# A change to a kernel

A Trainium2 kernel in raw Bass. Each change is traced through the code before it is run; then its result is given, and at the end why.

## The inputs

From the reference program:

~~~python
D_MODEL = 1024
BATCH = 1
SEQ = 256
DEPTH = 2
SC_GROUPS = 8
SC_WIDTH = 512
SC_WIDTH_CONV = 3
CF_GROUPS = 8
CF_WIDTH = 512
CF_WIDTH_CONV = 31
EV_IN = 3 * SC_WIDTH + 2 * CF_WIDTH
EV_OUT_IN = SC_WIDTH + CF_WIDTH
LRU_HEADS = 8
LRU_WIDTH = 512
LRU_BLOCK = LRU_WIDTH // LRU_HEADS
LRU_CONV = 4
LRU_C = 8.0
DIL_PATTERNS = ((128, 1), (512, 4), (2048, 16))
N_DIL_GROUPS = len(DIL_PATTERNS)
DIL_HEADS = 4
DIL_HEAD_DIM = 64
DIL_OUT = DIL_HEADS * DIL_HEAD_DIM
DIL_QKV = N_DIL_GROUPS * DIL_OUT
ATTN_BLOCK = 128
OD_IN = 2 * LRU_WIDTH + 3 * DIL_QKV
OD_OUT_IN = LRU_WIDTH + DIL_OUT
D_FF = 2816
FFN_CONV = 3
N_EVEN = (DEPTH + 1) // 2
N_ODD = DEPTH // 2
EPS = 1e-6
MIX_WIDTH = D_MODEL
POOL_WIDTH = MIX_WIDTH // 2
POOL_WINDOWS = (2, 4, 8, 16)
POOL_GROUPS = len(POOL_WINDOWS)
POOL_GC = POOL_WIDTH // POOL_GROUPS
N_HEADS = 4
QK_NOPE = 128
QK_ROPE = 64
V_HEAD = 128
QK_HEAD = QK_NOPE + QK_ROPE
MLA_WIDTH = N_HEADS * V_HEAD
Q_LORA = 384
KV_LORA = 256
Q_BLOCK = 128
def setup_inputs(seed=0):
    out = dict(first_inputs(seed))
    for name, value in second_inputs(seed + 1).items():
        if name != "x":
            out[name + "_2"] = value
    return out
def setup_inputs(seed=0):
    import zlib
    import numpy as np
    out = dict(_drawn_inputs(seed))
    spreads = {}
    factors = {'ev_cf_conv_b': 4.728,
     'ev_cf_ln_b': 8.0,
     'od_lru_conv_b': 3.863,
     'od_lru_ba': 32.679,
     'od_lru_bx': 8.0,
     'od_q_norm_g': 8.0,
     'od_k_norm_g': 8.0,
     'ffn_conv_b': 8.0,
     'ada_b_2': 6.86,
     'ffn1_norm_2': 8.0,
     'mix_norm_2': 6.043,
     'pool_scale_2': 6.293,
     'q_a_norm_2': 8.0,
     'kv_a_norm_2': 8.0,
     'ffn2_norm_2': 8.0}
    for name, (base, spread) in spreads.items():
        noise = np.random.default_rng([zlib.crc32(name.encode()), seed]).standard_normal(out[name].shape)
        drawn = base * np.exp(spread * noise) if base else spread * noise
        out[name] = __import__('jax').numpy.asarray(drawn.astype(out[name].dtype))
    for name, factor in factors.items():
        out[name] = (out[name] * factor).astype(out[name].dtype)
    return out
~~~

## The kernel

This version passes the check below. Parts that the changes do not touch are left out, as marked.

~~~python
from contextlib import ExitStack
import concourse.bass as bass
from concourse import mybir
F32 = mybir.dt.float32
F32R = mybir.dt.float32r
BF16 = mybir.dt.bfloat16
I32 = mybir.dt.int32
ALU = mybir.AluOpType
ACT = mybir.ActivationFunctionType
AX = mybir.AxisListType
P = 128
D = 1024
S = 256
KD = D // P
# ... lines 15 to 18 left out
RW = S + 2
NB = S // P
RAW = 3
# ... lines 22 to 67 left out
    for e in order:
        for g in range(len(free)):
            if free[g] >= e[3]:
                break
        else:
            free.append(P)
            g = len(free) - 1
        cols[e[0]] = g * P + P - free[g]
        free[g] -= e[3]
    return cols, len(free), [P - f for f in free]
PCOL, NPG, PG_ROWS = place_params()
CONST = {}
# ... lines 80 to 86 stand in the diff
NCONST = const_layout()
NFIRST = 2 * P + 2
NSEL = 12 * 64
def constants():
    import numpy as np
    c = np.zeros((P, NCONST + NSEL), np.float32)
    def put(name, v):
        a, n = CONST[name]
        c[:v.shape[0], a:a + n] = v.reshape(v.shape[0], n)
    put("ident", np.eye(P, dtype=np.float32))
    q = np.arange(P)[:, None]
    k = np.arange(2 * P)[None, :]
    steps = P + q - k
    m = np.zeros((P, 3, 2 * P), np.float32)
    for g, (window, dil) in enumerate(((128, 1), (512, 4), (2048, 16))):
# ... lines 102 to 108 stand in the diff
    for i in range(12):
        c[i, NCONST + 64 * i:NCONST + 64 * (i + 1)] = 1.0
    put("heads", h)
    r = np.zeros((64, 64), np.float32)
    for i in range(32):
        r[i + 32, i] = -1.0
        r[i, i + 32] = 1.0
    rr = np.zeros((P, P), np.float32)
    rr[:64, :64] = rr[64:, 64:] = r
    put("rot", rr)
    put("krdup", np.concatenate([np.eye(64), np.eye(64)], 1).astype(np.float32))
    put("krrot", np.concatenate([r, r], 1))
    e = np.zeros((P, 4, 16), np.float32)
    for g in range(4):
        w = 2 ** (g + 1)
        e[:, g] = (w / np.minimum(np.arange(16) + 1, w)).astype(np.float32)
    put("edge", e)
    inv = (np.float32(1.0) / np.power(np.float32(10000.0), np.arange(0, 64, 2, dtype=np.float32) / np.float32(64))).astype(np.float32)
    put("freq", np.tile(inv, 4)[:, None])
    pk = np.zeros((P, 7), np.float32)
    pk[:, 3] = 1.0
    put("pick", pk)
    put("eps", np.full((P, 1), EPS, np.float32))
    return c
class Steps:
    def __init__(self, eng, sem):
        self.eng, self.sem, self.n = eng, sem, 0
    def mark(self, ins):
        ins.then_inc(self.sem, 1)
# ... lines 138 to 141 left out
    def link(self, ins):
        self.wait(self.mark(ins))
# ... lines 144 to 171 left out
SUM_PARTS = {"fa0": 1, "w0": 1, "fa1": 1, "w1": 1}
NORMS = ["mix0", "ffn0", "mix1", "ffn1", "fa0", "w0", "fb0", "fa1", "w1", "fb1", "final"]
# ... lines 174 to 178 left out
ADA_GAP = {"od": 4, "fa0": 3, "w0": 4, "fa1": 3, "w1": 4}
AC_AT = {"ffn0": 0, "ffn1": 0, "fa0": 1536, "fb0": 0, "fa1": 1536}
ADA_FROM = dict(zip(ADA_GAP, ADA_SUMS))
# ... lines 182 to 188 left out
TWO_PI = 6.283185307179586
def two_pi_parts():
    import math
    parts, rest = [], TWO_PI
    for _ in range(3):
        e = math.floor(math.log2(rest)) - 7
        part = math.floor(rest / 2.0 ** e) * 2.0 ** e
        parts.append(part)
        rest -= part
    return parts + [rest]
def build(nc, A, const, out):
    ctx = ExitStack()
    with ctx:
        def sb(name, shape, dt=F32):
            return ctx.enter_context(nc.sbuf_tensor(name, shape, dt))
# ... lines 204 to 209 left out
        X = sb("X", [P, KD, S])
        HP = sb("HP", [P, KD, 2, S], F32R)
        HH, HL = HP[:, :, 0, :], HP[:, :, 1, :]
        T = sb("T", [P, KD, S])
# ... lines 214 to 224 left out
        BI = sb("BI", [P, 8])
        AR = sb("AR", [P, D])
        PR = sb("PR", [P, (NPG - 1) * P + PG_ROWS[-1]])
# ... lines 228 to 231 left out
        CA = sb("CA", [P, KD])
        SM = sb("SM", [P, 48])
# ... lines 234 to 236 left out
        RS = sb("RS", [P, 512])
# ... lines 238 to 240 left out
        PS = ctx.enter_context(nc.psum_tensor("PS", [P, 8, 512], F32))
        def bank(i, a=0, n=512, rows=slice(0, P)):
            return PS[rows, i, a:a + n]
        def banks(i, n):
            return PS[:, i:i + n, :].rearrange("p b c -> p (b c)")
        def cn(name, rows=P):
            a, n = CONST[name]
            return CN[0:rows, a:a + n]
# ... lines 249 to 252 left out
        def pairs(ap, w=S):
            return ap.rearrange("p (t s) -> p t s", s=w)
        def over(ap, n):
            return ap.unsqueeze(1).to_broadcast([ap.shape[0], n, ap.shape[1]])
        DG = WK[:, 1024:3072].rearrange("p (i c) -> p i c", c=P)
        pe_taps = [(t, k) for t in range(4) for k in range(DVE_TAPS, TAPS)]
        mask = cn("mask").rearrange("p (g k) -> p g k", g=3)
# ... lines 260 to 272 left out
        dv, av = sem("dv"), sem("av")
# ... lines 274 to 290 left out
        def ev(name):
            if name not in events:
                events[name] = sem("ev_" + name)
            return events[name]
# ... lines 295 to 339 left out
        def parts_of(n):
            c = UNIT_SIZE.get(n, UNIT)
            src = raw[:, n % RAW, 0:c]
            if n - U0["q_b0"] not in (0, 1) and n - U0["q_b1"] not in (0, 1):
                return [(lambda w: w[:, n % SPL, 0:c], src)]
            src = src.rearrange("p (k h c) -> p k h c", k=3, h=2)
# ... lines 346 to 351 left out
        def _(sp):
# ... lines 353 to 355 left out
            def load(n, src, view, off=0):
# ... lines 357 to 359 left out
                sp.dma_start(view(slot), src).then_inc(raw_in[n % RAW], 16)
# ... lines 361 to 401 left out
            for name, src, index, rows in param_rows():
# ... lines 403 to 406 left out
                dst = AR[r:r + rows, g * P:(g + 1) * P]
                if name in ("qng", "kng"):
                    for h in range(2):
                        sp.dma_start(dst[:, 64 * h:64 * h + 64], v.unsqueeze(0)).then_inc(par_in, 16)
# ... lines 411 to 413 left out
                sp.dma_start(dst, v.rearrange("(t p) -> t p", p=P)).then_inc(par_in, 16)
# ... lines 415 to 432 left out
            sp.dma_start(Z[:, 4096:4096 + D], A["final_norm_2"].unsqueeze(0).to_broadcast([P, D])).then_inc(ev("fin_in"), 16)
# ... lines 434 to 440 left out
        def _(pool):
# ... lines 442 to 463 left out
            for h in range(8):
                for W, src in ((PW, A["od_lru_wa"]), (PX, A["od_lru_wx"])):
                    s = 64 * (h % 2)
                    pool.dma_start(W[s:s + 64, h // 2, s:s + 64], src[0, h]).then_inc(aux_in[0], 16)
# ... lines 468 to 489 left out
        def _(pe):
            mm = pe.matmul
            H, F = (HH, HL), (FH, FL)
            def raw_unit(n, dst, shift, first=None, between=None, narrow=P):
# ... lines 494 to 498 left out
                parts = (range(6), range(6, KD)) if first and whole else (range(4), range(4, KD)) if first else (range(KD),)
                for part in parts:
                    if not whole and part[0]:
                        pe.wait_ge(split_done, n + 1)
                    for m in range(2):
                        for k in part:
                            if first and m == 0 and k % 2 == 0:
                                pe.wait_ge(hr_ready, v + k // 2 + 1)
                            for a in (0, 1):
                                mm(bank(dst + m, 0, width, slice(0, rows[m])), lhsT=w(a, k, m * P, rows[m]), rhs=XH[:, k, 0:width],
                                   start=k == 0 and a == 0, stop=False, skip_group_check=True)
                if first:
                    between()
                for part in parts:
                    for m in range(2):
                        for k in part:
                            if first and m == 0 and k % 2 == 0:
                                pe.wait_ge(lr_ready, v + k // 2 + 1)
                            last = mm(bank(dst + m, 0, S, slice(0, rows[m])), lhsT=w(0, k, m * P, rows[m]), rhs=XL[:, k, :],
                                      start=False, stop=k == KD - 1, skip_group_check=True)
                last.then_inc(w_used, 1)
            def product(dst, lhs, rhs, k_tiles, first=True, fill=None):
# ... lines 521 to 523 left out
                for i, (k, a, b) in enumerate(order):
                    if fill and k % 2 == 0 and a == 0:
                        pe.wait_ge((hh_ready, h_ready)[b], FILL[fill] + k // 2 + 1)
                    last = mm(dst, lhsT=lhs(a, k), rhs=rhs(b, k), start=first and i == 0,
                              stop=first and i == len(order) - 1, skip_group_check=not first)
                return last
            def paired(bk, lhs, k_tiles, fill=None):
                if fill:
                    for k in range(k_tiles):
                        if k % 2 == 0:
                            pe.wait_ge(hh_ready, FILL[fill] + k // 2 + 1)
                        for a in (0, 1):
                            mm(bank(bk, 0, S), lhsT=lhs(a, k), rhs=HH[:, k, :], start=k == 0 and a == 0, stop=False,
                               skip_group_check=True)
                    for k in range(k_tiles):
                        if k % 2 == 0:
                            pe.wait_ge(h_ready, FILL[fill] + k // 2 + 1)
                        last = mm(bank(bk, S, S), lhsT=lhs(0, k), rhs=HL[:, k, :], start=k == 0, stop=k == k_tiles - 1,
                                  skip_group_check=True)
                    return last
                for k in range(k_tiles):
                    mm(pairs(bank(bk)), lhsT=lhs(0, k), rhs=HP[:, k], start=k == 0, stop=False, skip_group_check=True)
                    last = mm(bank(bk, 0, S), lhsT=lhs(1, k), rhs=HH[:, k, :], start=False, stop=k == k_tiles - 1,
                              skip_group_check=True)
                return last
            def spin(n, bk=5):
                for _ in range(n):
                    mm(pairs(bank(bk), P), lhsT=ZB[:], rhs=over(ZB[:], 4), start=True, stop=True)
# ... lines 552 to 559 left out
            def ada_sum_rows(name, bk):
                n, at = ADA_GAP[name], AC_AT[ADA_FROM[name]]
# ... lines 562 to 564 left out
                for h in range(2):
                    for v in range(n):
                        last = mm(bank(bk + h, 0, 512, slice(0, 4)), lhsT=cn("pick")[:, 3 - v:7 - v],
                                  rhs=Z[:, at + v * D + 512 * h:at + v * D + 512 * h + 512], start=v == 0, stop=v == n - 1)
                last.then_inc(ada_rows, 1)
            def ada_turn(name, bk):
                pe.wait_ge(ada_taken, list(ADA_GAP).index(name) + 1)
                for t in range(KD):
                    last = pe.transpose(bank(bk, 4 * t, 4), AR[0:4, t * P:(t + 1) * P], cn("ident")[0:4, 0:4])
                last.then_inc(ada_used, 1)
            def norm(name):
                parts = (0, 4, 6) if name not in SUM_PARTS else (0, 4, 5, 6, 7)
                for i, t in enumerate(parts):
# ... lines 578 to 581 left out
                    last = mm(bank(7, 0, S), lhsT=cn("ones"), rhs=cols(WK, 0, KD)[:, t, :],
                              start=i == 0, stop=i == len(parts) - 1)
# ... lines 584 to 595 left out
            def half_unit(n, bk, fill, second, k_tiles=KD):
                w = weights(n, k_tiles)
                for m in range(2):
                    for k in range(4 * second, min(4 * second + 4, k_tiles)):
                        if m == 0 and k % 2 == 0:
                            pe.wait_ge(h_ready, FILL[fill] + k // 2 + 1)
                        for i, (a, b) in enumerate(((0, 0), (0, 1), (1, 0))):
                            last = mm(bank(bk, m * S, S), lhsT=w(a, k, m * P, P), rhs=H[b][:, k, :],
                                      start=m == 0 and k == 0 and i == 0, stop=False, skip_group_check=True)
                if second:
                    last.then_inc(w_used, 1)
            def turn_out(c):
                pe.wait_ge(x_ready, 4 * NORMS.index("final") + c + 1)
                for b in range(NB):
                    for t in (2 * c, 2 * c + 1):
                        last = pe.transpose(bank(4 + 2 * b + c // 2, (t % 4) * P, P), X[:, t, b * P:(b + 1) * P], cn("ident"))
                    if c % 2:
                        last.then_inc(ev("out_turned"), 1)
            def ffn(f, name):
# ... lines 615 to 621 left out
                def down(n, par, j, off=0, ends=False, begins=False):
# ... lines 623 to 625 left out
                    for m in range(KD):
                        for i, (k, a, b) in enumerate((k, a, b) for k in range(2) for a, b in ((0, 0), (0, 1), (1, 0))):
                            last = mm(bank(m // 2, (m % 2) * S, S), lhsT=w(a, k, m * P, P), rhs=rhs(b, k),
                                      start=begins and i == 0 and m % 2 == 0, stop=False, skip_group_check=True)
# ... lines 630 to 653 left out
                        pe.wait_ge(h_ready, FILL[name] + 4)
                    wide(n0 + 5 + 3 * b, 4, off)
                    pe.wait_ge(u_sum, j + fb)
                    wide(n0 + 6 + 3 * b, 6, off)
                    down(n0 + 7 + 3 * b, 1 - b % 2, j - 1, off)
                with pe.Fori(0, 4) as i:
                    for b in range(2):
                        block(2 * i + (b + 2), b, i)
                block(NFB - 1, 8)
                if name in ADA_GAP:
                    pe.wait_ge(g_sum, fb + NFB)
                    ada_turn(name, 4)
# ... lines 666 to 683 stand in the diff
                    pe.wait_ge(ev(st + "_probs"), l * R + r + 1)
                    if r and rd["pt"] == rounds[r - 1]["pt"]:
                        pe.wait_ge(ev(st + "_turned"), l * R + r)
                    flat = banks(rd["pt"], rd["ns"])
                    for c in range(rd["w"] * len(rd["heads"]) // P):
                        last = pe.transpose(flat[:, c * P:(c + 1) * P],
                                            WK[:, rd["S"] + c * P:rd["S"] + (c + 1) * P], cn("ident"))
                    last.then_inc(ev(st + "_pt"), 1)
                def values(r):
                    rd = rounds[r]
                    pe.wait_ge(ev(st + "_turned"), l * R + r + 1)
                    if r and rd["o"] == rounds[r - 1]["o"]:
                        pe.wait_ge(ev(st + "_taken"), l * R + r)
                    for dst, chain in rd["values"]:
                        for i, (v, c) in enumerate(chain):
# ... lines 699 to 705 stand in the diff
            pe.wait_ge(mixn_in, 16)
            pe.transpose(bank(4, 0, KD), AR[0:KD, 640:768], cn("ident")[0:KD, 0:KD]).then_inc(ev("mixn_turned"), 1)
            for i in range(4):
                pe.wait_ge(x_half[i // 2], 16)
                for m in range(2):
                    for b in range(NB):
                        last = pe.transpose(bank(i, m * S + b * P, P), Z[:, b * D + (2 * i + m) * P:][:, 0:P], cn("ident"))
                last.then_inc(ev("x_turned"), 1)
            spin(14)
            def turn_params():
                pe.wait_ge(const2_in, 16)
                pe.wait_ge(par_in, 16 * N_PAR)
                pe.wait_ge(root, 1)
                for g in range(NPG):
                    r = PG_ROWS[g]
                    last = pe.transpose(bank(6 + g // 4, (g % 4) * P, r), AR[0:r, g * P:(g + 1) * P], cn("ident")[0:r, 0:r])
# ... lines 722 to 736 left out
            for i, (t, k) in enumerate(pe_taps):
                pe.wait_ge(ev("cf_diag"), i + 1)
                mm(bank(4 + t // 2, (t % 2) * S, S), lhsT=DG[:, i % DIAGS, :], rhs=cols(Z, EV["U"], 4, 30 + S)[:, t, k:k + S],
                   start=k == DVE_TAPS, stop=k == TAPS - 1).then_inc(ev("cf_tap"), 1)
            pe.wait_ge(ev("cf_conv"), 2)
            for t in range(4):
                last = mm(bank(7, 0, S), lhsT=cn("ones"), rhs=cols(Z, 1144, 4)[:, t, :], start=t == 0, stop=t == 3)
            last.then_inc(ev("ln_sum"), 1)
            pe.wait_ge(ev("ln_sq"), 1)
            for t in range(4):
                last = mm(bank(7, 0, S), lhsT=cn("ones"), rhs=cols(WK, 0, 4)[:, t, :], start=t == 0, stop=t == 3)
# ... lines 748 to 753 left out
            def qk_stat(i):
                pe.wait_ge(z_out, 9 + 4 + i + 1)
                mm(bank(7, rows=slice(0, 12)), lhsT=cn("heads")[:, 10 - 2 * i:22 - 2 * i],
                   rhs=WK[:, (i % 2) * 512:(i % 2 + 1) * 512], start=i == 0, stop=i == 5).then_inc(ev("qk_stat"), 1)
            first_units(U0["od_in"], "mix1")
            for u in range(3, 13):
# ... lines 760 to 763 left out
                if u in (3, 4):
                    pe.wait_ge(aux_in[0], 16 * 16)
                    for t in (2 * u - 6, 2 * u - 5):
# ... lines 767 to 769 left out
                        mm(bank(4 + t % 2, 0, S), lhsT=PW[:, t, :], rhs=T[:, t, :], start=True, stop=True)
                        mm(bank(4 + t % 2, S, S), lhsT=PX[:, t, :], rhs=T[:, t, :], start=True,
                           stop=True).then_inc(ev("lru_gates"), 1)
                if u == 5:
                    ada_turn("od", 6)
                if 5 <= u <= 10:
                    qk_stat(u - 5)
                if u == 11:
                    pe.wait_ge(ev("lru_tanh"), 4)
                    pe.wait_ge(ada_out, ADA["od"] + ADA_GAP["od"])
                    pe.wait_ge(z_out, 20)
                    pe.wait_ge(sel_in, 16)
                    pe.wait_ge(ev("qk_r"), 1)
                    for i, b in enumerate(QK_BANK):
# ... lines 784 to 790 stand in the diff
            od = U0["od_out"]
            scores(0)
            half_unit(od, 6, "y_od", False, 6)
            scores(1)
            turn(0)
            scores(2)
            spin(3, 7)
            values(0)
            turn(1)
            pe.wait_ge(ev("dil_taken"), 1)
            spin(4, 7)
            values(1)
            turn(2)
            pe.wait_ge(ev("dil_taken"), 2)
            spin(4, 7)
            values(2)
# ... lines 807 to 810 left out
            for l in range(2):
# ... lines 812 to 816 left out
                for u in range(3, 5):
# ... lines 818 to 820 left out
                    if u == 3:
                        pe.wait_ge(ev("mq_sq"), 3 * l + 3)
                        for a, c, k in ((0, 0, 3), (3, S, 2)):
                            for t in range(k):
                                last = mm(bank(7, c, S), lhsT=cn("ones"), rhs=cols(WK, 0, 5)[:, a + t, :],
# ... lines 826 to 841 left out
                for h in range(QH):
                    last = product(bank(3 + h // 2, (h % 2) * S, S), lambda p, k: w(p, k, 256 * h, P),
                                   lambda p, k: H[p][:, 3 + k, :], 2)
                last.then_inc(ev("kn_full"), 1)
                pe.wait_ge(ev("q_out"), 3 * l + 3)
                mm(bank(6), lhsT=cn("rot"), rhs=Z[:, ML["QR"]:ML["QR"] + 512], start=True, stop=True)
                mm(bank(0, 0, S), lhsT=cn("krdup", 64), rhs=Z[0:64, ML["KX"]:ML["KX"] + S], start=True, stop=True)
                mm(bank(0, S, S), lhsT=cn("krrot", 64), rhs=Z[0:64, ML["KX"]:ML["KX"] + S], start=True,
                   stop=True).then_inc(ev("rot_full"), 1)
                ada_turn(f"w{l}", 2)
                for b in range(NB):
                    last = product(bank(5 + 2 * b), lambda p, k: H[p][:, 3 + k, b * P:(b + 1) * P],
# ... lines 854 to 861 stand in the diff
                pe.wait_ge(aux_in[1 + l], 16)
                pe.wait_ge(ev("pool_diff"), 4 * l + 4)
                for g in range(4):
                    last = mm(bank(6 + g // 2, (g % 2) * S, S), lhsT=PW[:, g, :],
                              rhs=cols(WK, 2176, 4)[:, g, :], start=True, stop=True)
# ... lines 867 to 872 stand in the diff
                values(0)
                half_unit(n0 + 1, 5, fill, False)
                turn(1)
                pe.wait_ge(ev("y_pool"), 4 * l + 4)
                spin(3, 7)
                values(1)
                half_unit(n0 + 2, 6, fill, False)
                for u in range(3):
                    half_unit(n0 + u, 4 + u, fill, True)
                project(n0 + 3, 7)
                ffn(3 + 2 * l, f"fb{l}")
            for c in range(1, 4):
                turn_out(c)
        @block.scalar
        def _(act):
# ... lines 888 to 890 left out
            act.dma_start(SIN[:].bitcast(I32), A["positions_2"].to_broadcast([P, S])).then_inc(pos_in, 16)
            def hi(n, off=0):
# ... lines 893 to 897 left out
                for dst, src in parts_of(n):
                    last = A_(dst(wh), src, ACT.Copy)
                last.then_inc(hi_done, 1)
            def raw(name, c, gain, shift=None, after=None):
# ... lines 902 to 904 left out
                if gain is not None:
                    if shift is not None and c in (0, 2):
                        A_(XH[:, 2 * c:2 * c + 4, S:RW], SH[:, shift, 2 * c:2 * c + 4, :], ACT.Copy)
                    for t in (2 * c, 2 * c + 1):
                        last = A_(XH[:, t, 0:S], X[:, t, :], ACT.Copy, scale=gain(t))
                    last.then_inc(hr_ready, 1)
                for i in {0: (0,), 1: (1,), 2: (), 3: (2, 3)}[c]:
                    A_(cols(WK, 0, KD)[:, 2 * i:2 * i + 2, :], X[:, 2 * i:2 * i + 2, :], ACT.Square).then_inc(sq_ready, 1)
# ... lines 913 to 915 left out
            def norm(name, shift=None, deferred=None):
# ... lines 917 to 920 left out
                A_(RT[:, 0:S], bank(7, 0, S), ACT.Sqrt, scale=1.0 / D, bias=cn("eps")).then_inc(root, 1)
                def half(i):
                    for c in (i, i + 1):
# ... lines 924 to 926 left out
                        else:
                            for t in (2 * c, 2 * c + 1):
                                last = A_(HH[:, t, :], T[:, t, :], ACT.Identity, bias=MOD[:, shift + t:shift + t + 1])
# ... lines 930 to 940 left out
            def ffn(f, chain):
                n0, fb, conv = U0[FFNS[f]], f * NFB, f < 2
                def part(j, par, ng, nu, nd, off=0, mid=None):
                    C = WK[:, par * 512:(par + 1) * 512]
                    G = WK[:, 1024 + par * 512:1536 + par * 512]
                    E = WK[:, 2048 + par * 512:2560 + par * 512]
# ... lines 947 to 950 left out
                    if not start:
                        A_(pairs(E), PS[:, 4:6, S:], ACT.Copy).then_inc(g_copy, 1)
                    if conv:
                        act.wait_ge(g_sum, j + (fb + 1))
                        for m in range(2):
                            c = PCOL[f"fcw{f}"] + 2 * 22 + m
                            b = PCOL[f"fcb{f}"] + m
                            last = A_(C[:, m * S:(m + 1) * S], E[:, m * S:(m + 1) * S], ACT.Identity,
                                      scale=PR[:, bass.ds(2 * j + c, 1)], bias=PR[:, bass.ds(2 * j + b, 1)])
# ... lines 960 to 965 left out
                    if start and not conv:
                        for m in range(2):
                            last = A_(C[:, m * S:(m + 1) * S], C[:, m * S:(m + 1) * S], ACT.Silu,
                                      bias=BI[:, 4 * j + m:4 * j + m + 1])
# ... lines 970 to 975 left out
                    if not start:
                        A_(pairs(G), PS[:, 6:8, S:], ACT.Copy).then_inc(u_copy, 1)
# ... lines 978 to 981 left out
                    if isinstance(j, int) and j == 0:
                        A_(TF[0], pairs(G), ACT.Copy).then_inc(fh_ready, 1)
# ... lines 984 to 990 left out
                last = f == len(FFNS) - 1
                with act.Fori(0, 3 if last else 4) as i:
                    for b in range(2):
                        part(2 * i + (2 + b), b, n0 + 5 + 3 * b, n0 + 6 + 3 * b, n0 + 7 + 3 * b, i)
                for j in range(8 if last else 10, NFB):
                    part(j, j % 2, n0 - 1 + 3 * j, n0 + 3 * j, n0 + 1 + 3 * j)
            def softmax(st, l, rounds):
                R = len(rounds)
                def exps(r):
                    rd = rounds[r]
                    act.wait_ge(ev(st + "_max"), l * R + r + 1)
# ... lines 1002 to 1008 stand in the diff
                    rd = rounds[r]
                    act.wait_ge(ev(st + "_pt"), l * R + r + 1)
                    if r and rd["PT"] == rounds[r - 1]["PT"]:
                        act.wait_ge(ev(st + "_o"), l * R + r)
                    n = rd["w"] * len(rd["heads"])
                    A_(WK[:, rd["PT"]:rd["PT"] + n], banks(rd["pt"], rd["ns"])[:, 0:n],
                       ACT.Copy).then_inc(ev(st + "_turned"), 1)
                return exps, turned
            act.wait_ge(f_ready, 1)
            A_(SM[:, 13:14], SM[:, 15:16], ACT.Copy)
            act.wait_ge(ev("mixn_out"), 1)
# ... lines 1020 to 1030 left out
            def diag(i):
# ... lines 1032 to 1034 left out
                A_(DG[:, i % DIAGS, :], cn("ident"), ACT.Copy, scale=pc("cfw", 4 * k + t)).then_inc(ev("cf_diag"), 1)
            n0 = U0["ev_in"]
            for u in range(8):
# ... lines 1038 to 1042 left out
                if u == 1:
                    act.wait_ge(z_out, 2)
                    A_(WK[:, 0:512], WK[:, 0:512], ACT.Tanh, scale=0.5).then_inc(ev("g_tanh"), 1)
# ... lines 1046 to 1048 left out
                elif u == 3:
                    act.wait_ge(z_out, 3)
                    A_(WK[:, 512:1024], b, ACT.Tanh, scale=0.5).then_inc(ev("g_tanh"), 1)
# ... lines 1052 to 1057 left out
                if u == 5:
# ... lines 1059 to 1062 left out
                    A_(SM[:, 32:36], SM[:, 32:36], ACT.Exp, scale=-1.0).then_inc(ev("lam_exp"), 1)
# ... lines 1064 to 1076 left out
            A_(RT[:, 0:S], bank(7, 0, S), ACT.Sqrt, scale=1.0 / CF, bias=cn("eps")).then_inc(ev("ln_root"), 1)
# ... lines 1078 to 1080 left out
            for t in range(4):
                A_(T[:, 4 + t, :], cols(Z, EV["A"], 4)[:, t, :], ACT.Silu, scale=pc("lng", t),
                   bias=pc("lnb", t)).then_inc(ev("y_cf"), 1)
# ... lines 1084 to 1090 left out
            def lru_tanh(t):
                act.wait_ge(ev("lru_gates"), t + 1)
                b = 4 + t % 2
                A_(T[:, 4 + t, :], bank(b, 0, S), ACT.Tanh, scale=0.5, bias=SM[:, t:t + 1])
                A_(WK[:, 1024 + t * S:1024 + (t + 1) * S], bank(b, S, S), ACT.Tanh, scale=0.5,
                   bias=SM[:, 4 + t:5 + t]).then_inc(ev("lru_tanh"), 1)
            def lru_decay(t):
                act.wait_ge(ev("lru_tanh"), t + 1)
                A_(T[:, 4 + t, :], T[:, 4 + t, :], ACT.Tanh, scale=SM[:, 8 + t:9 + t],
                   bias=SM[:, 8 + t:9 + t]).then_inc(ev("lru_decay"), 1)
            for u in range(13):
# ... lines 1102 to 1120 left out
                else:
                    A_(cols(Z, OD["V"], 2, QKV)[:, :, 256 * (u - 10):256 * (u - 9)], pairs(b),
                       ACT.Copy).then_inc(z_out, 1)
                if u == 10:
                    act.wait_ge(ev("qk_stat"), 6)
                    A_(RT[0:12, :], bank(7, rows=slice(0, 12)), ACT.Sqrt, bias=cn("eps", 12)).then_inc(ev("qk_root"), 1)
# ... lines 1127 to 1137 left out
            rounds = dilated_rounds()
            exps, turned = softmax("dil", 0, rounds)
            def taken(r):
                rd = rounds[r]
                act.wait_ge(ev("dil_o"), r + 1)
                t = rd["heads"][0] // 2
                n = len(rd["heads"]) // 2
                A_(T[:, 4 + t:4 + t + n, rd["b"] * P:(rd["b"] + 1) * P],
# ... lines 1146 to 1167 left out
            for l in range(2):
# ... lines 1169 to 1179 left out
                for u in range(5):
# ... lines 1181 to 1191 left out
                    elif u == 2:
                        act.wait_ge(ev("mq_raw"), 3 * l + 3)
                        z = Z[:, ML["C"] + 1024:][:, 0:S]
                        A_(z, z, ACT.Identity, bias=BI[:, 4:5]).then_inc(ev("mq_out"), 1)
# ... lines 1196 to 1202 left out
                    if u == 4:
                        act.wait_ge(ev("mq_normed"), 5 * l + 5)
                        A_(HH[:, 0:5, :], pairs(Z[:, 0:1280]), ACT.Copy).then_inc(hh_ready, 1)
                    hi(n0 + u + 3)
                    if u == 3:
                        act.wait_ge(ev("mq_stat"), l + 1)
                        A_(RT[:, 0:S], bank(7, 0, S), ACT.Sqrt, scale=1.0 / 384, bias=cn("eps"))
                        A_(RT[:, S:2 * S], bank(7, S, S), ACT.Sqrt, scale=1.0 / 256,
                           bias=cn("eps")).then_inc(ev("mq_root"), 1)
# ... lines 1212 to 1221 left out
                A_(Z[:, ML["KN"]:ML["KN"] + 1024], banks(3, 2), ACT.Copy).then_inc(ev("kn_out"), 1)
# ... lines 1223 to 1226 left out
                rounds = latent_rounds()
                exps, turned = softmax("mla", l, rounds)
                def taken(r):
                    rd = rounds[r]
                    act.wait_ge(ev("mla_o"), 2 * l + r + 1)
                    A_(T[:, 4:8, r * P:(r + 1) * P], pairs(bank(rd["o"]), P), ACT.Copy).then_inc(ev("mla_taken"), 1)
# ... lines 1233 to 1253 left out
            for b in range(NB):
# ... lines 1255 to 1257 left out
                A_(SM[:, 32 + b:33 + b], SM[:, 17 + 2 * b:18 + 2 * b], ACT.Sqrt, scale=1.0 / D,
                   bias=SM[:, 28 + b:29 + b]).then_inc(ev("out_root"), 1)
            for b in range(NB):
                act.wait_ge(ev("out_r"), b + 1)
                o = Z[:, b * D:b * D + 512]
                A_(o, o, ACT.Copy, scale=SM[:, 36 + b:37 + b]).then_inc(ev("o_early"), 1)
        @block.vector
        def _(dve):
# ... lines 1266 to 1274 left out
            def ada_read(name, bk=6):
                at, n = ADA[name], ADA_GAP[name]
# ... lines 1277 to 1279 left out
            def raw_lo(name, c, gain):
                at = 4 * NORMS.index(name) + c + 1
                dve.wait_ge(hr_ready, at)
                dve.wait_ge(x_ready, at)
# ... lines 1284 to 1328 left out
            def residual(i, gate, bk):
                if gate is None:
                    x = X[:, 2 * i:2 * i + 2, :]
                    tt(x, pairs(bank(bk)), x, ALU.add).then_inc(x_ready, 1)
                    return
                for t in (2 * i, 2 * i + 1):
                    last = stt(X[:, t, :], bank(bk, (t % 2) * S, S), gate(t), X[:, t, :], ALU.mult, ALU.add)
                last.then_inc(x_ready, 1)
            def out_units(n0, name, gain, gate=None, at=range(4)):
                for u in range(4):
                    dve.wait_ge(w_used, n0 + u + 1)
                    residual(u, gate, at[u])
# ... lines 1341 to 1346 left out
            def ada_step(at, at_z, off, k):
                step = KD * at + k
                dve.wait_ge(ada_in[k % ADA_RING], 16 * (step // ADA_RING + 1) + 16 * (KD // ADA_RING) * off)
                total, w = Z[:, bass.ds(off * D + at_z, D)], ada[:, k % ADA_RING]
                if k == 0:
                    ins = ts(total, w, CA[:, 0:1], None, ALU.mult)
                else:
                    dve.wait_ge(ada_sum, KD * off + step)
                    ins = stt(total, w, CA[:, k:k + 1], total, ALU.mult, ALU.add)
                ins.then_inc(ada_sum, 1)
            def ffn(f, name, gain, gate=None, chain=None, at_end=None):
# ... lines 1358 to 1360 left out
                def part(j, par, ng, nu, nd, off=0, ks=(), mid=None):
# ... lines 1362 to 1365 left out
                    C = WK[:, par * 512:(par + 1) * 512]
                    G = WK[:, 1024 + par * 512:1024 + (par + 1) * 512]
                    E = WK[:, 2048 + par * 512:2560 + par * 512]
                    start = isinstance(j, int) and j < 2
                    if start:
                        dve.wait_ge(w_used, ng + 1)
                        ins = tt(pairs(E if conv else C), PS[:, 4:6, 0:S], over(RS[:, 0:S], 2), ALU.mult)
                        if not conv:
                            ins = dve.tensor_reduce(BI[:, 4 * j:4 * j + 2], PS[:, 4:6, S:RW], AX.X, ALU.add)
                        ins.then_inc(g_sum, 1)
                    else:
                        dve.wait_ge(g_copy, j + fc)
                        tt(pairs(E if conv else C), PS[:, 4:6, 0:S], pairs(E), ALU.add).then_inc(g_sum, 1)
# ... lines 1379 to 1391 left out
                    if start:
                        dve.wait_ge(w_used, nu + 1)
                        ins = tt(pairs(G), PS[:, 6:8, 0:S], over(RS[:, 0:S], 2), ALU.mult)
                        if not conv:
                            ins = dve.tensor_reduce(BI[:, 4 * j + 2:4 * j + 4], PS[:, 6:8, S:RW], AX.X, ALU.add)
                        ins.then_inc(u_sum, 1)
                    else:
                        dve.wait_ge(u_copy, j + fc)
                        tt(pairs(G), PS[:, 6:8, 0:S], pairs(G), ALU.add).then_inc(u_sum, 1)
# ... lines 1401 to 1414 left out
                    if isinstance(j, int) and j == 0:
                        tt(TF[1], pairs(G), TF[0].bitcast(F32), ALU.subtract).then_inc(fl_ready, 1)
# ... lines 1417 to 1424 left out
                steps = [((4 * b,), (4 * b + 1,), (4 * b + 2, 4 * b + 3)) if sums else () for b in range(2)]
                n = sums or 3
                with dve.Fori(0, n) as i:
                    for b in range(2):
                        part(2 * i + (2 + b), b, n0 + 5 + 3 * b, n0 + 6 + 3 * b, n0 + 7 + 3 * b, i, steps[b])
# ... lines 1430 to 1444 left out
            def attention(st, l, rounds):
                R = len(rounds)
                def masked(r):
                    rd = rounds[r]
                    n, w = len(rd["heads"]), rd["w"]
                    c = n * w
                    dve.wait_ge(ev(st + "_scores"), l * R + r + 1)
                    if r >= 2:
                        dve.wait_ge(ev(st + "_pt"), l * R + r - 1)
                    flat = banks(rd["s"], rd["ns"])[:, 0:c]
                    s = WK[:, rd["S"]:rd["S"] + c]
                    if st == "dil":
                        m = mask[:, :, P:2 * P] if rd["b"] == 0 else mask
                        kk = m.shape[2]
                        if rd["b"] == 0:
                            shape = lambda a: a.rearrange("p (h g k) -> p h g k", h=n, k=kk)
                            m = m.unsqueeze(1).to_broadcast([P, n, 3, kk])
                        else:
# ... lines 1463 to 1475 stand in the diff
                def probs(r):
                    rd = rounds[r]
                    n, w = len(rd["heads"]), rd["w"]
                    dve.wait_ge(ev(st + "_exp"), exps(r))
                    c = 16 + 16 * (r % 2)
                    own.link(dve.reciprocal(SM[:, c + 12:c + 12 + n], SM[:, c + 8:c + 8 + n]))
                    for i in range(n):
                        s = WK[:, rd["S"] + i * w:rd["S"] + (i + 1) * w]
                        last = ts(s, s, SM[:, c + 12 + i:c + 13 + i], None, ALU.mult)
                    last.then_inc(ev(st + "_probs"), 1)
                return masked, probs
            dve.memset(SM[:, 15:16], 0.0).then_inc(f_ready, 1)
            dve.memset(SM[:, 14:15], 0.0).then_inc(fl_ready, 1)
            def angles():
                dve.wait_ge(pos_in, 16)
                ang, k, r = WK[:, 3072:3328], WK[:, 3328:3584], WK[:, 3584:3840]
                own.link(dve.tensor_copy(ang, SIN[:].bitcast(I32)))
                own.link(ts(ang, ang, cn("freq"), None, ALU.mult))
                big = 1.5 * 2.0 ** 23
                own.link(ts(k, ang, 1.0 / TWO_PI, big, ALU.mult, ALU.add))
                own.link(ts(k, k, -big, None, ALU.add))
                src = ang
                for part in two_pi_parts():
                    own.link(stt(r, k, -part, src, ALU.mult, ALU.add))
                    src = r
                r2 = WK[:, 3840:4096]
                own.link(ts(r2, r, TWO_PI / 4, None, ALU.add))
                own.link(ts(k, r2, TWO_PI / 2, -TWO_PI, ALU.is_gt, ALU.mult))
                own.link(tt(r2, r2, k, ALU.add))
# ... lines 1505 to 1510 left out
            for i in range(4):
                dve.wait_ge(ev("x_turned"), i + 1)
                dve.tensor_copy(X[:, 2 * i:2 * i + 2, :], pairs(bank(i))).then_inc(x_ready, 1)
# ... lines 1514 to 1524 left out
            def gain_cols(l, i):
                m = 72 * l + 24 * i
                own.link(stt(GM[:, 3 * l + i, :], MOD[:, m + 8:m + 16], 1.0, pc(f"n{i + 1}{l}", 0, KD), ALU.add, ALU.mult))
            def half_cols(l, i):
                m = 72 * l + 48 * i
                own.link(ts(HG[:, 2 * l + i, :], MOD[:, m + 16:m + 24], 0.5, None, ALU.mult))
            def shift_cols(l, i):
                m = MOD[:, 72 * l + 24 * i:72 * l + 24 * i + 8]
                own.link(dve.tensor_copy(SH[:, 3 * l + i, :, 0], m))
                own.link(tt(SH[:, 3 * l + i, :, 1], m, SH[:, 3 * l + i, :, 0].bitcast(F32), ALU.subtract))
            n0 = U0["ev_in"]
            U = cols(Z, EV["U"], 4, 30 + S)
            V = cols(Z, EV["V"], 4)
            own.mark(dve.memset(U[:, :, 0:30], 0.0))
            padded = own.mark(dve.memset(cols(Z, EV["P"], 4, 2 + S)[:, :, 0:2], 0.0))
            for u, dst in enumerate((Z[:, EV["A"]:EV["A"] + 512], WK[:, 0:512], Z[:, EV["A"] + 512:EV["A"] + 1024])):
                dve.wait_ge(w_used, n0 + u + 1)
                b = (0, 4, 2)[u]
                tt(pairs(dst), PS[:, b:b + 2, 0:S], over(RS[:, 0:S], 2), ALU.mult).then_inc(z_out, 1)
# ... lines 1544 to 1556 left out
            for i in range(2):
# ... lines 1558 to 1561 left out
                own.link(ts(g, g, 0.5, 0.5, ALU.mult, ALU.add))
                tt(U[:, 2 * i:2 * i + 2, 30:], pairs(g), pairs(Z[:, EV["A"] + 512 * i:][:, 0:512]),
# ... lines 1564 to 1566 left out
            for i, name in enumerate(("lba", "lbx")):
                own.mark(ts(SM[:, 4 * i:4 * i + 4], pc(name, 0, 4), 0.5, None, ALU.mult))
            own.mark(ts(SM[:, 12:13], pc("qng"), 0.125, None, ALU.mult))
            e, z, z2, p = (SM[:, 32 + 4 * i:36 + 4 * i] for i in range(4))
            lam = pc("lam", 0, 4)
            stt(e, lam, -1.0, lam, ALU.mult, ALU.max).then_inc(ev("lam_abs"), 1)
            def lru_cols():
                dve.wait_ge(ev("lam_exp"), 1)
                own.link(ts(z, e, 2.0, None, ALU.add))
                own.link(dve.reciprocal(z, z))
                own.link(tt(z, z, e, ALU.mult))
                own.link(tt(z2, z, z, ALU.mult))
                own.link(ts(p, z2, 1.0 / 15, 1.0 / 13, ALU.mult, ALU.add))
                for d in (11, 9, 7, 5, 3, 1):
                    own.link(tt(p, p, z2, ALU.mult))
                    own.link(ts(p, p, 1.0 / d, None, ALU.add))
                own.link(tt(p, p, z, ALU.mult))
                own.link(ts(z, lam, -1.0, 0.0, ALU.mult, ALU.max))
                own.link(stt(p, p, 2.0, z, ALU.mult, ALU.add))
                ts(SM[:, 8:12], p, 2.0, None, ALU.mult).then_inc(ev("lru_cols"), 1)
            marks, due = [], [n0 + 7 + i for i in range(6)]
            for k in range(DVE_TAPS):
                for t in range(4):
                    w = pc("cfw", 4 * k + t)
                    if k == 0:
                        ins = ts(V[:, t, :], U[:, t, 0:S], w, pc("cfb", t), ALU.mult, ALU.add)
                    else:
                        own.wait(marks[4 * (k - 1) + t])
                        ins = stt(V[:, t, :], U[:, t, k:k + S], w, V[:, t, :], ALU.mult, ALU.add)
                    marks.append(own.mark(ins))
# ... lines 1597 to 1603 left out
            for i in range(2):
                tt(SP_[:, 2 * i:2 * i + 2, 2:], pairs(bank(2 + i)), pairs(Z[:, EV["C"] + 512 * i:][:, 0:512]),
                   ALU.mult).then_inc(z_out, 1)
            dve.wait_ge(z_out, 9)
            C = cols(Z, EV["C"], 4)
# ... lines 1609 to 1621 left out
            for i in range(2):
                v = V[:, 2 * i:2 * i + 2, :]
                tt(v, v, pairs(bank(4 + i)), ALU.add).then_inc(ev("cf_conv"), 1)
            dve.wait_ge(ev("ln_sum"), 1)
            Dv = cols(Z, EV["A"], 4)
            stt(Dv, over(bank(7, 0, S), 4), -1.0 / CF, V, ALU.mult, ALU.add).then_inc(ev("ln_diff"), 1)
# ... lines 1628 to 1636 left out
            tt(Dv, Dv, over(RS[:, 0:S], 4), ALU.mult).then_inc(ev("ln_normed"), 1)
# ... lines 1638 to 1645 left out
            XP = cols(Z, OD["X"], 4, 3 + S)
# ... lines 1647 to 1649 left out
            for u, dst in enumerate(dsts):
                dve.wait_ge(w_used, n0 + u + 1)
                b = (0, 4, 2)[u]
                tt(dst, PS[:, b:b + 2, 0:S], over(RS[:, 0:S], 2), ALU.mult).then_inc(z_out, 1)
# ... lines 1654 to 1662 left out
            for k in range(4):
                for t in range(4):
                    w = pc("lcw", 4 * k + t)
                    if k == 0:
                        ins = ts(T[:, t, :], XP[:, t, 0:S], w, pc("lcb", t), ALU.mult, ALU.add)
                    else:
                        own.wait(marks[4 * (k - 1) + t])
                        ins = stt(T[:, t, :], XP[:, t, k:k + S], w, T[:, t, :], ALU.mult, ALU.add)
                    if k == 3:
                        ins.then_inc(ev("lru_xc"), 1)
# ... lines 1673 to 1721 left out
            rounds = dilated_rounds()
# ... lines 1723 to 1740 left out
            for l in range(2):
# ... lines 1742 to 1755 left out
                for u in range(3):
                    dve.wait_ge(w_used, n0 + u + 1)
                    b = (5, 0, 2)[u]
                    if u < 2:
                        tt(pairs(Z[:, ML["C"] + 512 * u:][:, 0:512]), PS[:, b:b + 2, 0:S], over(RS[:, 0:S], 2), ALU.mult)
                        dve.tensor_reduce(BI[:, 2 * u:2 * u + 2], PS[:, b:b + 2, S:RW], AX.X, ALU.add).then_inc(ev("mq_raw"), 1)
                    else:
# ... lines 1763 to 1765 left out
                        dve.tensor_reduce(BI[0:64, 5:6], PS[0:64, 3, S:RW], AX.X, ALU.add).then_inc(ev("mq_raw"), 1)
# ... lines 1767 to 1771 left out
                UP = cols(Z, ML["U"], 4, 16 + S)
# ... lines 1773 to 1783 left out
                tt(HL[:, 0:5, :], pairs(Z[:, 0:1280]), HH[:, 0:5, :].bitcast(F32), ALU.subtract).then_inc(h_ready, 1)
                lo(n0 + 7)
                dve.wait_ge(ev("pool_in"), 2 * l + 2)
                WA, WB = cols(WK, 0, 4, 16 + S), cols(WK, 1088, 4, 16 + S)
                src, dst, other = UP, WA, WB
                for g in range(4):
# ... lines 1790 to 1792 left out
                    src, dst, other = dst, other, dst
# ... lines 1794 to 1823 left out
                rounds = latent_rounds()
# ... lines 1825 to 1848 left out
            G = Z[:, 4096:4096 + D]
            for b in range(NB):
                dve.wait_ge(ev("out_sq"), b + 1)
                tt(Z[:, b * D:b * D + 512], bank(4 + 2 * b), G[:, 0:512], ALU.mult).then_inc(ev("out_gain"), 1)
                ts(SM[:, 28 + b:29 + b], SM[:, 16 + 2 * b:17 + 2 * b], 1.0 / D, EPS, ALU.mult, ALU.add).then_inc(ev("out_part"), 1)
            for b in range(NB):
                dve.wait_ge(ev("out_root"), b + 1)
                dve.wait_ge(ev("out_gain"), NB)
                dve.reciprocal(SM[:, 36 + b:37 + b], SM[:, 32 + b:33 + b]).then_inc(ev("out_r"), 1)
# ... lines 1858 to 1881 left out
~~~

## The check

Each version is built for the chip and then run in the instruction-level simulator with its race detector on. The run must end, and the outputs must be finite and agree with the reference within bounds. A version can fail by a data race, a semaphore race, a deadlock, NaN or inf, wrong values, a read of memory that it has not written, or a refusal by the build. The simulator fills memory that was never written with NaN and refuses most reads of bytes that still belong to an earlier tile.

## Change 1, to the kernel above

~~~diff
--- before.py
+++ after.py
@@ -80,7 +80,7 @@
 def const_layout():
     at = 0
     for name, n in (("ident", P), ("ones", P), ("freq", 1), ("eps", 1), ("mask", 3 * 2 * P), ("heads", 22), ("rot", P),
-                    ("cmask", 2 * P), ("krdup", P), ("krrot", P), ("pick", 7), ("edge", 4 * 16)):
+                    ("cmask", P), ("identb", P // 2), ("krdup", P), ("krrot", P), ("pick", 7), ("edge", 4 * 16)):
         CONST[name] = (at, n)
         at += n
     return at
@@ -102,7 +102,11 @@
         ok = (steps >= 0) & (steps <= window) & (steps % dil == 0)
         m[:, g] = np.where(ok, 0.0, -1e30)
     put("mask", m)
-    put("cmask", np.where(steps >= 0, 0.0, -1e30).astype(np.float32))
+    def halves(v):
+        bits = np.ascontiguousarray(v.astype(np.float32)).view(np.uint32) >> 16
+        return (bits[:, 0::2] | bits[:, 1::2] << 16).astype(np.uint32).view(np.float32)
+    put("cmask", halves(np.where(steps >= 0, 0.0, -1e30)))
+    put("identb", halves(np.eye(P)))
     put("ones", np.ones((P, P), np.float32))
     h = np.zeros((P, 22), np.float32)
     h[:64, 10] = h[64:, 11] = 1.0 / 64
@@ -666,18 +670,22 @@
                 down(n0 + 32, 0, NFB - 1, ends=True)
             def attend(st, l, rounds):
                 R = len(rounds)
+                def causal(r):
+                    rd = rounds[r]
+                    w = rd["w"]
+                    for i in range(rd["ns"]):
+                        mm(pairs(bank(rd["s"] + i), w), lhsT=cn("identb").bitcast(BF16),
+                           rhs=over(cn("cmask").bitcast(BF16)[:, 2 * P - w:2 * P], 512 // w), start=True, stop=False,
+                           skip_group_check=True)
                 def scores(r):
                     rd = rounds[r]
                     if r and rd["s"] == rounds[r - 1]["s"]:
                         pe.wait_ge(ev(st + "_masked"), l * R + r)
                     flat = banks(rd["s"], rd["ns"])
                     for at, (dst, parts) in enumerate(rd["scores"]):
-                        if at == len(rd["scores"]) // 2:
-                            last.then_inc(ev(st + "_even"), 1)
-                            pe.wait_ge(ev(st + "_even"), l * R + r + 1)
                         for i, (q, k) in enumerate(parts):
-                            last = mm(flat[:, dst:dst + k.shape[1]], lhsT=q, rhs=k, start=i == 0,
-                                      stop=i == len(parts) - 1)
+                            last = mm(flat[:, dst:dst + k.shape[1]], lhsT=q, rhs=k, start=i == 0 and st == "dil",
+                                      stop=i == len(parts) - 1, skip_group_check=st != "dil")
                     last.then_inc(ev(st + "_scores"), 1)
                 def turn(r):
                     rd = rounds[r]
@@ -699,7 +707,7 @@
                             last = mm(dst, lhsT=v, rhs=WK[:, rd["PT"] + c * P:rd["PT"] + (c + 1) * P],
                                       start=i == 0, stop=i == len(chain) - 1)
                     last.then_inc(ev(st + "_o"), 1)
-                return scores, turn, values
+                return causal, scores, turn, values
             pe.wait_ge(ev("zeros"), 1)
             spin(8)
             pe.wait_ge(const_in, 16)
@@ -784,7 +792,7 @@
                         mm(bank(b), lhsT=AR[:, i * P:(i + 1) * P], rhs=RS[:], start=True,
                            stop=True).then_inc(ev("qk_wide"), 1)
             rounds = dilated_rounds()
-            scores, turn, values = attend("dil", 0, rounds)
+            _, scores, turn, values = attend("dil", 0, rounds)
             pe.wait_ge(ev("qk_n"), 6)
             pe.wait_ge(ev("q_zero"), 4)
             pe.wait_ge(z_out, 22)
@@ -854,8 +862,9 @@
                                    lambda p, k: w(p, k, 0, 1024).rearrange("p (h c) -> p h c", c=256)[:, :, 128:256], 2)
                 last.then_inc(w_used, 1)
                 rounds = latent_rounds()
-                scores, turn, values = attend("mla", l, rounds)
+                causal, scores, turn, values = attend("mla", l, rounds)
                 pe.wait_ge(ev("rope"), 2 * l + 2)
+                causal(0)
                 pe.wait_ge(ev("kn_out"), l + 1)
                 scores(0)
                 pe.wait_ge(ev("v_out"), 2 * l + 2)
@@ -867,6 +876,7 @@
                 last.then_inc(ev("pool_full"), 1)
                 pe.wait_ge(ada_out, ADA[f"w{l}"] + ADA_GAP[f"w{l}"])
                 n0, fill = U0[f"w_out{l}"], f"yw{l}"
+                causal(1)
                 scores(1)
                 turn(0)
                 half_unit(n0, 4, fill, False)
@@ -1002,7 +1012,8 @@
                     c = 16 + 16 * (r % 2)
                     for i in range(len(rd["heads"])):
                         s = WK[:, rd["S"] + i * rd["w"]:rd["S"] + (i + 1) * rd["w"]]
-                        last = A_(s, s, ACT.Exp, bias=SM[:, c + 4 + i:c + 5 + i], scale=rd["scale"],
+                        src = s if st == "dil" else banks(rd["s"], rd["ns"])[:, i * rd["w"]:(i + 1) * rd["w"]]
+                        last = A_(s, src, ACT.Exp, bias=SM[:, c + 4 + i:c + 5 + i], scale=rd["scale"],
                                   accum_out=SM[:, c + 8 + i:c + 9 + i])
                         last.then_inc(ev(st + "_exp"), 1)
                 def turned(r):
@@ -1463,13 +1474,10 @@
                             shape = lambda a: a.rearrange("p (h k) -> p h k", h=n)
                             m = cn("mask").unsqueeze(1).to_broadcast([P, n, 3 * kk])
                         ins = tt(shape(s), shape(flat), m, ALU.add)
-                    else:
-                        m = cn("cmask")[:, 2 * P - w:2 * P].unsqueeze(1).to_broadcast([P, n, w])
-                        ins = tt(pairs(s, w), pairs(flat, w), m, ALU.add)
-                    ins.then_inc(ev(st + "_masked"), 1)
-                    dve.wait_ge(ev(st + "_masked"), l * R + r + 1)
+                        ins.then_inc(ev(st + "_masked"), 1)
+                        dve.wait_ge(ev(st + "_masked"), l * R + r + 1)
                     c = 16 + 16 * (r % 2)
-                    own.link(dve.tensor_reduce(SM[:, c:c + n], pairs(s, w), AX.X, ALU.max))
+                    own.link(dve.tensor_reduce(SM[:, c:c + n], pairs(s if st == "dil" else flat, w), AX.X, ALU.max))
                     ts(SM[:, c + 4:c + 4 + n], SM[:, c:c + n], -rd["scale"], None, ALU.mult).then_inc(ev(st + "_max"), 1)
                 def exps(r):
                     return sum(len(x["heads"]) for x in rounds) * l + sum(len(x["heads"]) for x in rounds[:r + 1])
~~~

### Trace

1. The diff, hunk by hunk.
 - `const_layout`: "cmask" goes from 256 to 128 columns, and "identb" (64) is new.
 - `constants`: `halves` packs bf16 pairs into fp32 words for both.
 - `attend`: `causal(r)` is new. `scores` loses the `_even` increment and wait for both "dil" and "mla". For "mla" it also loses `start=True`.
 - `return`, and the calls with 4 results: "dil" discards `causal`; "mla" issues `causal(0)` before the `kn_out` wait and `causal(1)` before `scores(1)`.
 - `exps`: for "mla" ScalarE reads the score banks in PSUM instead of WK.
 - `masked`: for "mla" the mask add and the `_masked` increment and wait go, and `tensor_reduce` reads PSUM.

2. Constants. `steps` is [128, 256], so `halves` gives [128, 128], which fits `put("cmask")`. The identity gives [128, 64], which fits n = 64. Even columns go to the low half and odd columns to the high half, so a bf16 view restores the column order. The bf16 form of -1e30 is 0xF149, and a doubled word 0xF149F149 is finite. The net size is 192 columns against 256, so space shrinks. The constant DMA lines are left out. Both names lie inside `CONST`, between "rot" and "krdup", and the latter is still read.

3. `causal` operands. With w = 128, `pairs(bank, 128)` is [128, 4, 128], and the moving operand takes columns 128:256 broadcast 4 times. With w = 256, it is [128, 2, 256] against columns 0:256 broadcast twice. Each matmul writes 512 columns, one bank. The stationary operand is a 128×128 bf16 identity, so both operands are bf16 and the output is fp32 PSUM. These operands are legal.

4. Does accumulation on the mask hold? `start=True` clears the bank and writes all 512 columns on 128 partitions. The Trainium skill's PSUM page says that a later matmul without `first_mm` adds where the bit is set. Every score column therefore starts from 0 or about -1e30. At -1e30 the score is absorbed in fp32, as in the earlier add. The row maximum comes from an unmasked column and the masked exponentials are 0. The values hold.

5. Could "mla" hang on `_masked`, which nothing increments for it now? `scores` waits only `if r and rd["s"] == rounds[r - 1]["s"]`. `latent_rounds` is left out. The printed order has `rope` before `causal(0)`, and bank 2 is taken by `ada_turn(f"w{l}", 2)`, whose `ada_out` wait precedes `causal(1)`. That fits separate score banks for the two rounds, so no equality is shown and the hang is not established.

6. `causal(0)` now precedes the `kn_out` wait, and ScalarE's `kn_out` copy reads `banks(3, 2)`. A clash needs round 0's score bank to be 3 or 4. The bank number is left out. The `rope` wait covers the readers of banks 0 and 6, which fits a score bank among those. No printed line shows a clash.

7. ScalarE's new PSUM reads. `exps` waits `ev(st + "_max")` at 2l + r + 1. That is incremented by the `ts` after `own.link(dve.tensor_reduce(...))`, and the reduce follows `_scores`. So PE writes, DVE reads and ScalarE reads of one round's banks are ordered. `turn(r)` waits `_probs`, and `probs` waits `_exp`, so transposes follow the exponentials. The WK score range is now first written by ScalarE after `_max`, later than DVE wrote it before, and DVE scales it only after `_exp`. This place closes.

8. The removed block. Before: halfway through the list, `last.then_inc(ev(st + "_even"), 1)` and `pe.wait_ge(ev(st + "_even"), l * R + r + 1)`. This PE wait on a PE completion held the second half of the score matmuls until the first half had finished. Question: does queue order alone cover that?

9. What the halves are. `DIL_HEAD_DIM` = 64. `taken` stores two heads per tile, `t = rd["heads"][0] // 2`, and the "heads" constant sets rows 0–63 and 64–127 as two heads. The event name and the split at `len // 2` fit even heads first, contracted on partitions 0–63, then odd heads on 64–127. The list in `dilated_rounds` is left out, but the mask code fixes the layout of a first-block round: `p (h g k)` with k = 128, so a head takes 384 columns.

10. Run a dil round with n = 4 heads, b = 0. Head 0 writes columns 0–383, in bank s. Head 1 writes 384–767, banks s and s+1. Head 2 writes 768–1151, banks s+1 and s+2. Head 3 writes 1152–1535, bank s+2. Even and odd heads share banks, each on all 128 query partitions and so on the same quadrants. Head 0 and head 1 meet in bank s, heads 1 and 2 in s+1, heads 2 and 3 in s+2.

11. Does TensorE order them? The TensorE page states that matmuls start and end in program order, yet K=64 tiles in different row groups overlap in the array. Program order thus does not keep the two streams apart, and the deleted wait was the only line that did.

12. The "mla" side. The nope parts contract 128 rows and the rope parts 64, with `krdup` filling both halves. A full-height matmul occupies every row group, which in the array likely separates an even rope part from an odd one when they alternate. In the array the exposure is weaker there and lies mainly in "dil", where `start` per group stays.

13. Weighing. The mask through PE, the PSUM reads and the constants hold. The `_masked` and bank questions rest on unprinted bank numbers. The strongest fault is the lost wait between even and odd row tiles in one bank: a PSUM conflict inside PE, met in the first dilated round. It depends on the hidden head order and on whether the checker models row tiles. The forecast is a data race, with a pass as the main alternative.

Verdict before the run: it fails with a data race (chance of passing: 42 in 100).

### Result

The version passed the check. It also gave the right result on a Trainium2 chip.

## Why change 1 passed

A near version failed with a data race:

~~~text
PsumBankConflict: PSUM bank conflict (core 0): DVE READ(PS) and the earlier PE WRITE(PS) both use PSUM bank 0, partitions 0-31, and nothing orders them: the earlier instruction is PE instruction #5974 and engine DVE is only synchronized with PE instructions through #5953.
Prior Instruction I-5456 :  PE Matmult out=[dt.float32@PS_set:[[4096, 128], [1, 512]]] in=[dt.bfloat16@CN_set+2480:[[3390, 128], [0, 4], [1, 128]], dt.bfloat16@CN_set+2608:[[3390, 128], [1, 128]]] start_tensor_calc=True stop_tensor_calc=False tile_size=(128, 128) tile_position=(0, 0) 
[cut]
~~~

From that version to this one:

~~~diff
--- before.py
+++ after.py
@@ -684,7 +684,4 @@
                     flat = banks(rd["s"], rd["ns"])
                     for at, (dst, parts) in enumerate(rd["scores"]):
-                        if at == len(rd["scores"]) // 2:
-                            last.then_inc(ev(st + "_even"), 1)
-                            pe.wait_ge(ev(st + "_even"), l * R + r + 1)
                         for i, (q, k) in enumerate(parts):
                             last = mm(flat[:, dst:dst + k.shape[1]], lhsT=q, rhs=k, start=i == 0 and st == "dil",
@@ -867,6 +864,6 @@
                 rounds = latent_rounds()
                 causal, scores, turn, values = attend("mla", l, rounds)
+                pe.wait_ge(ev("rope"), 2 * l + 2)
                 causal(0)
-                pe.wait_ge(ev("rope"), 2 * l + 2)
                 pe.wait_ge(ev("kn_out"), l + 1)
                 scores(0)
~~~

The place most easily broken is `causal(0)`, which starts writing before the old `kn_out` gate. Shortly before it, PE fills `bank(0, 0, S)` and `bank(0, S, S)` with the `krdup` and `krrot` products, which DVE likely reads for the rotary step. The mask matmul overwrites that bank.

The line that keeps it right is `pe.wait_ge(ev("rope"), 2 * l + 2)`, placed before `causal(0)`. In the near version `causal(0)` comes first. Its message names a PE write of bank 0 with moving operand `CN_set+2480:[[3390, 128], [0, 4], [1, 128]]`. By `const_layout`, `cmask` starts at fp32 column 1176, bf16 element 2352. Adding 128 gives 2480, and `identb` starts at 2608. That is `causal` with w = 128, one bank. The DVE read is not printed as an instruction; it is likely the rotary read, since DVE is synchronized only through #5953, before #5974.

The deciding rule is the message's: a DVE read and a PE write in one bank and quadrant need an order. The Trainium skill's PSUM page says the same of the chip. Later accesses are chained by `_scores`, `_max`, `_exp` and `_probs`.

Dropping `_even` did no harm in the simulator or in the chip run. Likely the dilated queries are zero-padded to full height, as `pe.wait_ge(ev("q_zero"), 4)` suggests, so no two row tiles meet.

The trace in hindsight. Step 9 likely went wrong. It says the event name and split "fit even heads first, contracted on partitions 0–63, then odd heads on 64–127", and takes 64-row operands from the name `_even` and from head packing. The operand height was never checked. The context of the diff prints `pe.wait_ge(ev("q_zero"), 4)` right before the dilated scores. A wait on zeroing queries points to padding, with which each matmul would span all 128 rows; the zeroing itself is not printed. Steps 10 and 11 recount correctly and cite a true rule, but apply it to row tiles that step 9 only supposed. Step 13 then ranked that supposition first.

Step 12's 64-row rope parts were likewise assumed. The passing version has no such wait, and neither run showed the fault.

Step 6 reached the right line, saying that `rope` "covers the readers of banks 0 and 6", but spent its question on `kn_out`. Round 0 uses bank 0 by the message, so banks 3 and 4 do not meet it. Step 5's no-hang finding agrees with the run.

To carry over. When a mask or other seed matmul is issued ahead of the scores, find the last reader of its PSUM bank and the wait that covers it. Before calling a removed PE wait a row-tile conflict, check whether the operands are zero-padded to full height.
